# Transformer layer with mixed attention branches, gated feed-forward and key-value memory

A Trainium2 kernel in Tile, and a series of changes to it. Each change is traced through the code, then its result is given.

Weights stream through `order` as chunks: `dma_one` loads a chunk, `split_one` splits it into a float32r high and low part, and `next_chunk` hands the pair out by position. `project` and `project_t` accumulate three products per block on PE in `accp` banks and pass each finished bank to a `done` function. Side work such as norms, attention heads and pooling windows lives in generators on `Lanes`; each `next_chunk` after the first steps every lane once, so Python control flow sets the order in which instructions are issued. Scratch is carved by `Carve` out of 128 by 4096 fp32 slabs that share the tag `big`. The framework follows the reads and writes of each tile and places the semaphore waits between engines.

## The inputs

The reference program's inputs, by name, type and shape:

~~~text
x: float32 [1, 256, 2048]
w_in: float32 [1, 2048, 5400]
w_out: float32 [1, 2048, 2048]
norm_mix: float32 [1, 2048]
norm_ffn: float32 [1, 2048]
q_gain: float32 [1, 64]
k_gain: float32 [1, 64]
cmp_pos: float32 [1, 2, 32, 64]
cmp_w1: float32 [1, 2, 2048, 64]
cmp_w2: float32 [1, 2, 64, 64]
rel_table: float32 [32, 8]
conv_w: float32 [1, 3, 512]
sgu_w: float32 [1, 8, 128, 128]
sgu_b: float32 [1, 8, 128]
group_gain: float32 [1, 2048]
w_ffn_gate: float32 [1, 2048, 5632]
w_ffn_up: float32 [1, 2048, 5632]
w_ffn_down: float32 [1, 5632, 2048]
p_2: float32 [1, 1, 256, 256]
positions_2: int32 [1, 256]
mix_norm_gain_2: float32 [1, 2048]
w_in_2: float32 [1, 2048, 2112]
w_pool_2: float32 [1, 4, 256, 256]
pool_scale_2: float32 [1, 1024]
q_lat_gain_2: float32 [1, 512]
kv_lat_gain_2: float32 [1, 512]
w_uq_2: float32 [1, 512, 1536]
w_ukv_2: float32 [1, 512, 2048]
q_norm_gain_2: float32 [1, 192]
k_norm_gain_2: float32 [1, 192]
w_out_2: float32 [1, 2048, 2048]
ffn_norm_gain_2: float32 [1, 2048]
w_pq_2: float32 [1, 2048, 2048]
sub_k1_2: float32 [1, 8, 128, 128]
sub_k2_2: float32 [1, 8, 128, 128]
expert_u_2: float32 [1, 16384, 2048]
expert_v_2: float32 [1, 16384, 2048]
ple_norm_gain_2: float32 [1, 2048]
w_ple_gate_2: float32 [1, 2048, 2048]
w_ple_proj_2: float32 [1, 256, 2048]
~~~

## The kernel

This version passes the check below. Parts that the changes do not touch are left out, as marked.

~~~python
import numpy as np
import concourse.bass as bass
import concourse.tile as tile
from concourse import mybir
F32 = mybir.dt.float32
F32R = mybir.dt.float32r
BF = mybir.dt.bfloat16
I32 = mybir.dt.int32
U32 = mybir.dt.uint32
AF = mybir.ActivationFunctionType
OP = mybir.AluOpType
AX = mybir.AxisListType
T = 256
D = 2048
DFF = 5632
NEG = -1.0e30
CH = 1024
GORD = [3, 2, 1, 0]
HORD = [0, 4, 1, 5, 2, 6, 3, 7]
def blocks(w):
    k, c = w.shape
    b = w.reshape(k // 128, 128, c // 128, 128).transpose(2, 0, 1, 3).reshape(-1, 8, 128, 128)
    return np.ascontiguousarray(b.transpose(0, 2, 1, 3)).reshape(-1, 128, CH)
def rows(w, n):
    k, c = w.shape
    return np.ascontiguousarray(w.reshape(k // (128 * n), n, 128, c).transpose(0, 2, 1, 3)).reshape(-1, 128, n * c)
def cols(v):
    return v.reshape(-1, 128).T
COLS = {}
CONST = {}
def rel_bucket_np(n):
    import math
    n = np.maximum(n, 0)
    nf = np.maximum(n, 1).astype(np.float32)
    large = 16 + (np.log(nf / np.float32(16)) / np.float32(math.log(64)) * np.float32(16)).astype(np.int32)
    return np.where(n < 16, n, np.minimum(large, 31))
def layout(i):
# ... lines 38 to 125 left out
    keep = {
        "ident": np.eye(128, dtype=f),
        "iota": np.tile(r.astype(f), (128, 1)),
        "sel2": (r[:, None] // 64 == np.arange(2)[None, :]).astype(f),
        "one": np.ones((128, 1), f),
        "invf": np.tile(inv, 4)[:, None],
        "inv16": np.tile(inv16.reshape(1, 64), (128, 1)),
# ... lines 133 to 137 left out
    mix = {
        "tri": (r[:, None] > r[None, :]).astype(f),
        "fut": np.where(r[:, None] >= r[None, :], f(NEG), f(0.0)).astype(f),
        "tril": (r[:, None] <= r[None, :]).astype(f),
        "flip": (r[:, None] + r[None, :] == 127).astype(f),
# ... lines 143 to 155 left out
    a["past"] = np.tile(np.where(dist < 0, f(NEG), f(0.0)).astype(f), (8, 1))
    a["cmaskb"] = np.concatenate([(r < 64).astype(f)[None, :], np.where(r >= 64, f(NEG), f(0.0)).astype(f)[None, :]], axis=1)
    return a
class Lanes:
    def __init__(self, n):
        self.lanes = [[] for _ in range(n)]
    def add(self, lane, gen):
        self.lanes[lane].append(gen)
    def step(self):
        for lane in self.lanes:
            while lane:
                try:
                    next(lane[0])
                    break
                except StopIteration:
                    lane.pop(0)
    def finish(self, which=None):
        while any(self.lanes if which is None else [self.lanes[j] for j in which]):
            self.step()
def program(tc, A, out, stage=99, dbg=None):
# ... lines 176 to 178 left out
    pool = lambda name, bufs, **k: es.enter_context(tc.tile_pool(name=name, bufs=bufs, **k))
# ... lines 180 to 184 left out
    accp = pool("accp", 4, space=bass.MemoryType.PSUM)
    bgA = pool("bgA", 2, space=bass.MemoryType.PSUM)
    bgO = pool("bgO", 1, space=bass.MemoryType.PSUM)
    bgN = pool("bgN", 1, space=bass.MemoryType.PSUM)
    dram = pool("scratch", 1, space=bass.MemoryType.DRAM)
    es.enter_context(tc.manual_schedule())
    V, S, G, PE, SP = nc.vector, nc.scalar, nc.gpsimd, nc.tensor, nc.sync
    def slab(name, dt=F32):
        return big.tile([128, 4096], dt, name=name, tag="big")
    class Carve:
        def __init__(self, name, dt=F32):
            self.t, self.n = slab(name, dt), 0
        def __call__(self, *shape, p=128):
            n = int(np.prod(shape))
            assert self.n + n <= 4096, (self.n, shape)
            v = self.t[:p, self.n:self.n + n]
            self.n += n
            if len(shape) > 1:
                names = "abcd"[:len(shape)]
                v = v.rearrange("p (%s) -> p %s" % (" ".join(names), " ".join(names)),
                                **{k: s for k, s in zip(names, shape)})
            return v
    def bank(p, name):
        return p.tile([128, 512], F32, name=name, tag="bank")
    order = []
    def add(name, first=0, last=None, F=CH):
        ap = A[name]
        for j in range(first, ap.shape[0] if last is None else last):
            order.append((ap[j], ap.shape[2]))
    def add_kout(name, nk, half):
        ap = A[name]
        for j in range(nk):
            order.append((ap[j * 128:(j + 1) * 128, half * CH:(half + 1) * CH], CH))
    add("w_aq"); add("w_av"); add("w_av1"); add("w_dqk"); add("w_dv"); add("w_cu"); add("w_cv"); add("w_b")
    add("w_out1"); add("w_out2")
    if stage > 1:
        add("w_gu")
        add_kout("w_down", 44, 0); add_kout("w_down", 44, 1)
    if stage > 2:
        add("w_lat"); add("w_uk"); add("w_uv"); add("w_pc", 0, 4); add("w_uq"); add("w_pc", 4); add("w_pool")
        add("w_o2a"); add("w_o2b")
    if stage > 3:
        add("w_pq"); add("w_u")
        add_kout("w_v", 128, 0); add_kout("w_v", 128, 1)
    if stage > 4:
        add("w_pp"); add("w_pg")
    st = dict(dma=0, split=0, cur=-1, blk=8)
    raw, hi, lo = {}, {}, {}
    def dma_one(part=1):
        j = int(st["dma"])
        if j < len(order):
            src, F = order[j]
            a, b = int(st["dma"] % 1 * F), int((st["dma"] % 1 + part) * F)
            if a == 0:
                raw[j] = rawp.tile([128, CH], F32, name="raw", tag="raw")
            SP.dma_start(raw[j][:, a:b], src[:, a:b])
            st["dma"] += part
    def split_one(part=1):
        j = int(st["split"])
        if j < len(order):
            F = order[j][1]
            a, b = int(st["split"] % 1 * F), int((st["split"] % 1 + part) * F)
            if a == 0:
                hi[j] = hip.tile([128, CH], F32R, name="whi", tag="whi")
                lo[j] = lop.tile([128, CH], F32R, name="wlo", tag="wlo")
# ... lines 250 to 257 left out
    def until(name):
        while not flags.get(name):
            lanes.step()
    def next_chunk():
        if st["cur"] >= 0:
            del hi[st["cur"]], lo[st["cur"]]
            lanes.step()
        st["cur"] += 1
        while st["split"] <= st["cur"] + 2 and st["split"] < len(order):
            split_one()
        st["blk"] = 0
        return hi[st["cur"]], lo[st["cur"]]
    def next_block():
        if st["blk"] == 8:
            next_chunk()
        j = st["blk"]
        st["blk"] += 1
        c = st["cur"]
        return hi[c][:, j * 128:(j + 1) * 128], lo[c][:, j * 128:(j + 1) * 128]
    def mm3(ps, wh, wl, xh, xl, start, stop, **k):
        PE.matmul(ps, wh, xh, start=start, stop=False, **k)
        PE.matmul(ps, wh, xl, start=False, stop=False, **k)
        PE.matmul(ps, wl, xh, start=False, stop=stop, **k)
    def project(n, kb, x, done, k0=0, lag=0, ready=None):
        xh, xl = x
        pend = []
        for j in range(n):
            ps = bank(accp, "acc")
            for k in range(kb):
                wh, wl = next_block()
                mm3(ps[:, :T], wh, wl, xh[:, k0 + k], xl[:, k0 + k], k == 0, k == kb - 1)
            pend.append((j, ps))
            while pend and (ready is None or ready() or len(pend) > 3):
                if ready is not None and not ready():
                    while not ready():
                        lanes.step()
                jj, pp = pend.pop(0)
                done(jj, pp[:, :T])
        while pend:
            while ready is not None and not ready():
                lanes.step()
            jj, pp = pend.pop(0)
            done(jj, pp[:, :T])
    def project_t(widths, n_cols, x, done):
        xh, xl = x
        ps = [bank(accp, "acc") for _ in range(2)]
        nk = sum(widths)
        k = 0
        for w in widths:
            wh, wl = next_chunk()
            for j in range(w):
                h, l = wh[:, j * n_cols:(j + 1) * n_cols], wl[:, j * n_cols:(j + 1) * n_cols]
                for tt in range(2):
                    s = slice(tt * 128, tt * 128 + 128)
                    o = ps[tt][:, :n_cols]
                    PE.matmul(o, xh[:, k, s], h, start=k == 0, stop=False)
                    PE.matmul(o, xl[:, k, s], h, start=False, stop=False)
                    PE.matmul(o, xh[:, k, s], l, start=False, stop=k == nk - 1)
                k += 1
        st["blk"] = 8
        for tt in range(2):
            done(tt, ps[tt][:, :n_cols])
# ... lines 320 to 340 left out
    keep = const.tile([128, nkeep], F32, name="keep")
    colt = const.tile([128, A["cols"].shape[1]], F32, name="colt")
    K = lambda n: keep[:, CONST[n][0]:CONST[n][0] + CONST[n][1]]
    C = lambda n, j=None: colt[:, COLS[n][0]:COLS[n][0] + COLS[n][1]] if j is None else \
        colt[:, COLS[n][0] + j:COLS[n][0] + j + 1]
    ident, iota, sel2, one = K("ident"), K("iota"), K("sel2"), K("one")
    rtok = const.tile([128, 2, 2], F32, name="rtok")
    rb = const.tile([128, T], F32, name="rb")
    sm = const.tile([128, 4, 64], F32, name="sm")
    acc_sq = const.tile([128, T], F32, name="acc_sq")
    sq = const.tile([128, 2, T], F32, name="sq")
    def rsqrt(v, y, z):
        G.tensor_scalar(y.bitcast(I32), v.bitcast(I32), -0.5, float(0x5f3759df), op0=OP.mult, op1=OP.add)
        for _ in range(3):
            G.tensor_mul(z, y, y)
            G.tensor_mul(z, z, v)
            G.tensor_scalar(z, z, -0.5, 1.5, op0=OP.mult, op1=OP.add)
            G.tensor_mul(y, y, z)
    def spread(dst, col):
        PE.transpose(dst, col.to_broadcast([128, 128]), ident)
# ... lines 361 to 380 left out
    def part(h, l, src, gain):
        if gain is None:
            S.copy(h, src)
            (G if flags.get("gates") else V).tensor_sub(l, src, h.bitcast(F32))
        else:
            S.activation(h, src, AF.Identity, scale=gain)
            V.scalar_tensor_tensor(l, src, gain, h.bitcast(F32), op0=OP.mult, op1=OP.subtract)
    def x_block(j, x, gain, xh, xl, squares=True):
        part(xh[:, j], xl[:, j], x[:, j], gain[:, j:j + 1])
        if squares:
            x_square(j, x[:, j])
    def x_square(j, b, acc=acc_sq):
        s = sq[:, j % 2]
        if j == 0:
            S.activation(acc, b, AF.Square)
        else:
            S.activation(s, b, AF.Square)
            G.tensor_add(acc, acc, s)
    def residual(gain, xh, xl):
        def done(j, ps):
            V.tensor_add(x[:, j], x[:, j], ps)
            if j:
                x_block(j - 1, x, gain, xh, xl)
        return done
    def view3(t, n=16):
        return t[:, :n * T].rearrange("p (k t) -> p k t", t=T)
    def par(t):
        return view3(t[0]), view3(t[1])
    x = view3(slab("x"))
    xh, xl = view3(slab("xh", F32R)), view3(slab("xl", F32R))
    X = (xh, xl)
    x2 = view3(slab("x2"))
    G.memset(sm, 0.0)
    S.activation(sm[:, 3, 0:1], sm[:, 3, 0:1], AF.Square)
    p = bank(bgN, "pn")
    for _ in range(40):
        PE.matmul(p[:, :128], sm[:, 0, 0:1].bitcast(BF)[:, 0:1].to_broadcast([128, 128]), sm[:, 0:1].bitcast(BF)[:, 0, :128],
                  start=True, stop=True)
    SP.dma_start(colt, A["cols"])
    loads = [(0, 2), (2, 4), (4, 8), (8, 12), (12, 16)]
    for n, (a, b) in enumerate(loads):
        SP.dma_start(x[:, a:b], A["xt"][:, a:b])
        dma_one(0.5 if n < 2 else 1)
    SP.dma_start(keep, A["keep"])
    for n, (a, b) in enumerate(loads):
        for j in range(a, b):
            x_block(j, x, C("norm_mix"), xh, xl, False)
        if n != 3:
            split_one(0.5 if n < 2 else 1)
    for j in range(0, 16, 4):
        G.tensor_mul(x2[:, j:j + 4], x[:, j:j + 4], x[:, j:j + 4])
    def x2_sum():
        for _ in range(3):
            yield
        for n in (8, 4, 2):
            V.tensor_add(x2[:, 0:n], x2[:, 0:n], x2[:, n:2 * n])
            if n == 8:
                yield
        V.tensor_add(acc_sq, x2[:, 0], x2[:, 1])
        yield
    lanes.add(0, x2_sum())
    lanes.add(0, x_norm("n1", 0))
    cA = Carve("cA")
    q, ksw, kcv, vsw = cA(4, T), cA(2, T), cA(2, T), cA(2, T)
    oa = q
    cM = Carve("cM")
    mixc = cM(A["mixc"].shape[1])
    M = lambda n: mixc[:, CONST[n][0]:CONST[n][0] + CONST[n][1]]
# ... lines 449 to 451 left out
    rq = cM(2, 12)
    zp = cM(2, 258)
    wide = cM(2, 128)
    cQ = Carve("cQ")
    sq6 = cQ(6, T)
    gtmp = sq6[:, 0:4]
    junk = sq6[:, 4:6].rearrange("p a b -> p (a b)")
    kc, vc, ksq, qs, pc, pcm = cQ(16), cQ(128, p=16), cQ(16), cQ(2, 12), cQ(2, 8, 16), cQ(4, 8)
    sgub, ln, ct = cQ(4, 128), cQ(8), cQ(2, T)
    identb, futb = cQ(64).bitcast(BF), cQ(64).bitcast(BF)
    cg, bg, widec, acc_d = cA(2, T), cA(2, T), cA(128), cA(T)
    cZ = Carve("cZ")
    w1, zz, zb, zs, zc = cZ(2, 8, 128), cZ(2, 2, T), cZ(2, 8, 34), cZ(2, 34), cZ(2)
    w2, h1 = cZ(2, 64, p=64), cZ(2, 2, 16, p=64)
    cW = Carve("cW")
    gw = cW(8, 384)
    oh, past = cW(512, p=32), cW(512, p=8)
    relt, bv = gw[:32, 0, 0:8], cW.t[:8, 512:1024]
    def bias_gen():
        while not flags.get("n1"):
            yield
        G.dma_start(oh, A["bucket"])
# ... lines 474 to 478 left out
        for _ in range(3):
            yield
        p = bank(bgA, "pa")
        PE.matmul(p[:8, :], relt, oh, start=True, stop=True)
        V.tensor_add(bv, p[:8, :], past)
        scr = dram.tile([8, 512], F32, name="scr")
# ... lines 485 to 488 left out
        for h in range(0, 8, 2):
            p = bank(bgA, "pa")
            PE.matmul(p, M("flip"), gw[:, h:h + 2, :T], start=True, stop=True)
            S.copy(bias[:, h:h + 2], p.rearrange("p (h t) -> p h t", t=T))
            yield
        for tt in range(2):
            p = bank(bgA, "pa")
            a0 = 159 - 128 * tt
            pv = p[:, :120].rearrange("p (h n) -> p h n", n=15)
            PE.matmul(pv, M("flip"), gw[:, :, a0:a0 + 225:16], start=True, stop=True)
            S.copy(cbias[:, tt, :, :15], pv)
        G.tensor_copy(identb, ident)
        G.tensor_copy(futb, M("fut"))
        yield
    def w1_gen():
        while not flags.get("n1"):
            yield
        G.dma_start(w1.rearrange("p i a e -> p (i a e)"), A["cmp1"])
        G.dma_start(w2.rearrange("p i d -> p (i d)"), A["cmp2"])
        G.tensor_copy(zb[:, :, :, 32:34], C("cpos").rearrange("p (i a h) -> p i a h", i=2, a=8))
        yield
    lanes.add(1, bias_gen())
    lanes.add(3, w1_gen())
    def pairs(fn, dst, tag, acc):
        banks = []
        def po(b):
            if not banks:
                banks.append(bank(bgO, "po"))
            return banks[0][:, b % 2 * T:b % 2 * T + T]
        def lane(j):
            for b in range(4):
                yield from fn(j, b, lambda b=b: po(b))
                n = flags[(tag, b)] = flags.get((tag, b), 0) + 1
                if n == 2:
                    S.copy(dst[:, b], po(b))
                    x_square(b, po(b), acc)
                    flags[(tag, "done", b)] = True
                while b and not flags.get((tag, "done", b - 1)):
                    yield
        return lane
    def group_norm(o, gain, h, l, c, wait=None, name=None, acc=None):
        while wait is not None and not flags.get(wait):
            yield
        if acc is None:
            acc = c[:, 0]
            for j in range(2):
                S.activation(c[:, 2 * j:2 * j + 2], o[:, 2 * j:2 * j + 2], AF.Square)
            G.tensor_add(c[:, 0:2], c[:, 0:2], c[:, 2:4])
            G.tensor_add(acc, acc, c[:, 1])
            yield
        yield
        p = bank(bgN, "pn")
        for tt in range(2):
            PE.matmul(p[:, tt:tt + 1], acc[:, tt * 128:tt * 128 + 128], one, start=True, stop=True)
        v = sm[:, 0, 2:4]
        V.tensor_scalar(v, p[:, 0:2], 1.0 / 512, 1e-6, op0=OP.mult, op1=OP.add)
        rsqrt(v, sm[:, 1, 2:4], sm[:, 2, 2:4])
        yield
        yield
        p = bank(bgN, "pn")
        for tt in range(2):
            spread(p[:, tt * 128:tt * 128 + 128], sm[:, 1, 2 + tt:3 + tt])
# ... lines 551 to 560 left out
    def a_done(j, ps):
        if j < 4:
            S.activation(sq6[:, j], ps, AF.Square)
            V.tensor_scalar(q[:, j], ps, C("q_gain"), 0.125, op0=OP.mult, op1=OP.mult)
        elif j < 6:
            S.activation(sq6[:, j], ps, AF.Square)
            V.tensor_scalar(ksw[:, j - 4], ps, C("k_gain"), None, op0=OP.mult)
        else:
            V.tensor_mul(kcv[:, j - 6], ps, rb)
    project(8, 16, X, a_done, ready=lambda: flags.get("n1"))
    def cmp_keys():
        for h in range(2):
# ... lines 573 to 579 left out
        yield
        p = bank(bgN, "pn")
        for i in range(2):
            for a in range(8):
# ... lines 584 to 606 left out
        S.activation(ksq[:, :15], p[:, :15], AF.Square)
        V.tensor_scalar(kc[:, :15], p[:, :15], C("k_gain"), None, op0=OP.mult)
        yield
        yield
        p = bank(bgN, "pn")
        PE.matmul(p[:15, :2], ksq[:, :15], sel2, start=True, stop=True)
        v, y, t = sm[:15, 0, 36:38], sm[:15, 1, 36:38], sm[:15, 2, 36:38]
# ... lines 614 to 617 left out
        yield
        p = bank(bgN, "pn")
        PE.transpose(p[:, :15], widec[:15], ident[:15, :15])
        V.tensor_mul(kc[:, :15], kc[:, :15], p[:, :15])
        yield
        flags["kc"] = True
    lanes.add(3, cmp_keys())
    def qk_norm():
        p = bank(bgN, "pn")
        for tt in range(2):
            for j in range(6):
# ... lines 629 to 640 left out
        for i in range(2):
# ... lines 642 to 644 left out
            yield
            p = bank(bgN, "pn")
            for tt in range(2):
                PE.transpose(p[:, tt * 128:tt * 128 + 128], wide[:, tt], ident)
            V.tensor_mul(ksw[:, i], ksw[:, i], p[:, :T])
            yield
        flags["qk"] = True
    lanes.add(0, qk_norm())
    def av_done(tt, ps):
        S.activation(vsw[:, tt], ps[:, :256], AF.Identity, scale=rtok[:, tt, 0:1])
        e = sm[:, 3, tt * 24:tt * 24 + 24]
        V.tensor_scalar(e, ps[:, 256:280], rtok[:, tt, 0:1], None, op0=OP.mult)
        S.activation(e, e, AF.Exp, scale=-1.0)
        V.tensor_scalar(e, e, 1.0, None, op0=OP.add)
        V.reciprocal(gate[:, tt], e)
        flags["av"] = tt == 1
    project_t([3] * 5 + [1], 280, X, av_done)
    def cmp_probs():
        while not (flags.get("kc") and flags.get("av")):
            yield
        for j in range(2):
            p = bank(bgA, "pa")
            r = slice(64 * j, 64 * j + 64)
            for tt in range(2):
                o = p[:, tt * 64:tt * 64 + 64]
                for b in range(4):
                    PE.matmul(o[:, b * 16:b * 16 + 15], q[r, b, tt * 128:tt * 128 + 128], kc[r, :15], start=True, stop=True)
                V.tensor_mul(pc[:, tt, j::2, :15], o.rearrange("p (h n) -> p h n", n=16)[:, :, :15],
                             rq[:, tt, j:8:2][:, :, None].to_broadcast([128, 4, 15]))
        P = pc[:, :, :, :15]
        G.tensor_add(P, P, cbias[:, :, :, :15])
        yield
        m, s = pcm[:, 0:2], pcm[:, 2:4]
        V.tensor_reduce(m, P, axis=AX.X, op=OP.max)
        V.tensor_sub(P, P, m[:, :, :, None].to_broadcast([128, 2, 8, 15]))
        S.activation(P, P, AF.Exp)
        yield
        V.tensor_reduce(s, P, axis=AX.X, op=OP.add)
        V.reciprocal(s, s)
        V.tensor_mul(s, s, gate[:, :, 0:24:3])
        G.tensor_mul(P, P, M("cmask").rearrange("p (t h n) -> p t h n", t=2, h=8)[:, :, :, :15])
        G.tensor_mul(P, P, s[:, :, :, None].to_broadcast([128, 2, 8, 15]))
        yield
        flags["cmp"] = True
    nt = {}
    def nsa(j, b, po):
        while not (flags.get("qk") and flags.get("av")):
            yield
        if "c" not in nt:
            nt["c"] = Carve("nsat")
        if j not in nt:
            c = nt["c"]
            nt[j] = (c(2, T), c(5, 128), c(4, 2))
        s_, pt_, ss = nt[j]
        h = 2 * b + j
        r = slice(64 * j, 64 * j + 64)
        for tt in range(2):
            ns = 128 * (tt + 1)
            u0 = 128 if tt == 0 else 0
            p = bank(bgA, "pa")
            pv = p.rearrange("p (b s) -> p b s", b=2)[:, :, :ns]
            PE.matmul(pv, q[r, b, tt * 128:tt * 128 + 128], ksw[r, :, :ns], start=True, stop=True)
            sv = s_[:, :, :ns]
            V.scalar_tensor_tensor(sv, pv, rq[:, tt, h:h + 1], bias[:, h:h + 1, u0:u0 + ns].to_broadcast([128, 2, ns]),
                                   op0=OP.mult, op1=OP.add)
            V.tensor_reduce(ss[:, 0], sv, axis=AX.X, op=OP.max)
            G.tensor_scalar(ss[:, 1], ss[:, 0], -1.0, None, op0=OP.mult)
            yield
            for i in range(2):
                S.activation(sv[:, i], sv[:, i], AF.Exp, bias=ss[:, 1, i:i + 1], accum_out=ss[:, 2, i:i + 1])
            yield
            V.reciprocal(ss[:, 3], ss[:, 2])
            V.tensor_mul(ss[:, 3], ss[:, 3], gate[:, tt, h * 3 + 1:h * 3 + 3])
            for i in range(2):
                V.tensor_scalar(sv[:, i], sv[:, i], ss[:, 3, i:i + 1], None, op0=OP.mult)
            yield
            p = bank(bgA, "pa")
            for i in range(2):
                for k in range(tt + 1):
                    PE.transpose(p[:, (i * (tt + 1) + k) * 128:(i * (tt + 1) + k) * 128 + 128],
                                 s_[:, i, k * 128:k * 128 + 128], ident)
            nn = 2 * (tt + 1)
            S.copy(pt_[:, :nn], p[:, :nn * 128].rearrange("p (a t) -> p a t", t=128))
            if not flags.get("cmp"):
                while not flags.get("cmp"):
                    yield
                for _ in range(3 * j):
                    yield
            p = bank(bgA, "pa")
            PE.transpose(p[:15, :128], pc[:, tt, h, :15], ident)
            V.tensor_copy(pt_[:15, 4], p[:15, :128])
            yield
            o = po()[r, tt * 128:tt * 128 + 128]
            PE.matmul(o, vc[:15, 64 * j:64 * j + 64], pt_[:15, 4], start=True, stop=False)
            for i in range(2):
                for k in range(tt + 1):
                    PE.matmul(o, vsw[:, k, i * 128 + j * 64:i * 128 + j * 64 + 64], pt_[:, i * (tt + 1) + k],
                              start=False, stop=(i == 1 and k == tt))
            if tt == 0:
                yield
# ... lines 745 to 747 left out
    lanes.add(2, lnsa(1))
    cD = Carve("cD")
    dq, dk, dv = cD(4, T), cD(4, T), cD(2, 512)
    od = dq
    ob = cD(4, T)
    def d_done(j, ps):
        if j < 4:
            V.scalar_tensor_tensor(dq[:, j], ps, 0.125, rb, op0=OP.mult, op1=OP.mult)
        else:
            V.tensor_mul(dk[:, j - 4], ps, rb)
    project(8, 16, X, d_done)
    def dv_done(tt, ps):
        S.activation(dv[:, tt], ps, AF.Identity, scale=rtok[:, tt, 0:1])
    project_t([2] * 8, 512, X, dv_done)
    cS = {}
    def stick(j, b, po):
        while not flags.get(("a", "done", 3)):
            yield
        if "c" not in cS:
            cS["c"] = Carve("cS")
        if j not in cS:
            c = cS["c"]
            cS[j] = (c(384), c(384), c(384))
        t1, t2, t3 = cS[j]
        h = 2 * b + j
        r = slice(64 * j, 64 * j + 64)
        pz = bank(bgA, "pa")
        PE.matmul(pz[:, 0:256], dk[r, b, 0:128], dq[r, b, :], start=True, stop=False)
        PE.matmul(pz[:, 0:128], identb, futb, start=False, stop=True)
        PE.matmul(pz[:, 256:384], dk[r, b, 128:256], dq[r, b, 128:256], start=True, stop=False)
        PE.matmul(pz[:, 256:384], identb, futb, start=False, stop=True)
        z = pz[:, :384]
        yield
        S.activation(t1, z, AF.Abs)
# ... lines 782 to 788 left out
        yield
        pt = bank(bgA, "pa")
        PE.matmul(pt[:, 0:256], M("tri"), t2[:, 0:256], start=True, stop=False)
        PE.matmul(pt[:, 128:256], M("ones"), t2[:, 256:384], start=False, stop=True)
# ... lines 793 to 795 left out
        yield
        o = po()
        PE.matmul(o[r, 0:256], dv[:, 0, h * 64:h * 64 + 64], t3[:, 0:256], start=True, stop=False)
        PE.matmul(o[r, 128:256], dv[:, 1, h * 64:h * 64 + 64], t3[:, 256:384], start=False, stop=True)
    ldone = pairs(stick, od, "d", acc_d)
    lanes.add(1, ldone(0))
    lanes.add(2, ldone(1))
    cC = Carve("cC")
    u, vt, oc, wt = cC(4, T), cC(2, 512), cC(4, T), cC(8, 128)
    G.dma_start(wt.rearrange("p h q -> p (h q)"), A["sguw"])
# ... lines 806 to 809 left out
    def u_done(j, ps):
        V.tensor_mul(u[:, j], ps, rb)
        S.activation(u[:, j], u[:, j], AF.Gelu_apprx_tanh)
    project(4, 16, X, u_done)
    def cv_done(tt, ps):
        S.activation(vt[:, tt], ps, AF.Gelu_apprx_tanh, scale=rtok[:, tt, 0:1], accum_out=ln[:, tt:tt + 1])
    project_t([2] * 8, 512, X, cv_done)
    def sgu():
        mu, va, y, z = ln[:, 0:2], ln[:, 2:4], ln[:, 4:6], ln[:, 6:8]
# ... lines 819 to 827 left out
        for b in range(4):
            p = bank(bgN, "pn")
            for j in range(2):
                for tt in range(2):
# ... lines 832 to 864 left out
    def o1_done(j, ps):
        V.tensor_add(x[:, j], x[:, j], ps)
# ... lines 867 to 893 left out
        def parts(v):
            c1 = float(np.float32(np.floor(v * 2.0 ** 11 / 2.0 ** np.ceil(np.log2(v))) / 2.0 ** 11 * 2.0 ** np.ceil(np.log2(v))))
            r1 = v - c1
            c2 = float(np.float32(np.floor(r1 * 2.0 ** 11 / 2.0 ** np.ceil(np.log2(r1))) / 2.0 ** 11 * 2.0 ** np.ceil(np.log2(r1))))
            return c1, c2, float(np.float32(v - c1 - c2))
# ... lines 899 to 927 left out
    def gu_done(j, ps):
        f, k = divmod(j, 2)
        i = f % 2
        if k == 0:
            V.tensor_mul(fg[:, i], ps, rb)
            S.activation(fg[:, i], fg[:, i], AF.Silu)
        else:
            V.tensor_mul(fu[:, i], ps, rb)
            G.tensor_mul(hblk(f), fg[:, i], fu[:, i])
    lanes.add(3, rope_tables())
    ring = slab("ring", F32R).rearrange("p (n s t) -> p n s t", s=2, t=T)
    def act_of(src):
        cnt = [0]
        def act(half, k):
            j = cnt[0] % 8
            cnt[0] += 1
            part(ring[:, j, 0], ring[:, j, 1], src(half, k), None)
            return ring[:, j, 0], ring[:, j, 1]
        return act
    act = act_of(lambda half, k: hblk(k))
    first = {}
    def gu_done2(j, ps):
        gu_done(j, ps)
        if j in (83, 85):
            n = (j - 83) // 2
            first[n] = act(0, n)
    project(88, 16, (xh, xl), gu_done2, ready=lambda: flags.get("n2"))
    xh, xl = view3(slab("xh", F32R)), view3(slab("xl", F32R))
    def blocks_gen(js, x, gain, xh, xl):
        for j in js:
            x_block(j, x, gain, xh, xl)
            if j % 2:
                yield
    def down_evac(half, ps):
# ... lines 962 to 965 left out
        if half == 0:
            lanes.add(0, g)
        else:
            for _ in g:
                pass
# ... lines 971 to 975 left out
    lanes.add(0, x_norm("n3", 3))
    cN = Carve("cN")
    qn, kn = cN(8, T), cN(8, T)
    cV = Carve("cV")
    vm, qr = cV(2, 1024), cV(4, T)
    rot = cV(128)
# ... lines 982 to 984 left out
    cm = cV(256, p=1)
    cmb = cV(128, p=1).bitcast(BF)
    G.dma_start(rot, A["rotc"])
    G.dma_start(cm, A["cmaskb"])
    G.tensor_copy(cmb, cm)
    lp = slab("lp", F32R).rearrange("p (w s k t) -> p w s k t", w=2, s=2, t=T)
    def lat_done(j, ps):
        if j == 8:
            V.tensor_mul(kr, ps, rb)
            return
        V.tensor_mul(lat[:, j], ps, rb)
        if j == 3:
            lanes.add(0, group_norm(lat[:, 0:4], C("kvlat"), lp[:, 1, 0], lp[:, 1, 1], ltmp, None, "kv"))
        if j == 7:
            lanes.add(0, group_norm(lat[:, 4:8], C("qlat"), lp[:, 0, 0], lp[:, 0, 1], ltmp, None, "ql"))
    project(9, 16, (xh, xl), lat_done, ready=lambda: flags.get("n3"))
    cP = slab("cP")
    xp = cP[:, :4 * 272].rearrange("p (k t) -> p k t", t=272)
    pa = cP[:, 4 * 272:6 * 272].rearrange("p (k t) -> p k t", t=272)
    pb = cP[:, 6 * 272:8 * 272].rearrange("p (k t) -> p k t", t=272)
    pd = cP[:, 8 * 272:8 * 272 + 512].rearrange("p (k t) -> p k t", t=T)
    sq2 = cP[:, 8 * 272 + 512:8 * 272 + 1536].rearrange("p (k t) -> p k t", t=T)
    G.memset(xp[:, :, 0:16], 0.0)
    dl = slab("dl", F32R).rearrange("p (s k t) -> p s k t", s=2, t=T)
    def window(n):
        g = GORD[n]
        w = 2 << g
        i = (n % 2) * 2
        src = xp[:, i:i + 2]
        cur, o, step = src, 0, 1
        bufs = [pa, pb]
        for lv in range(g + 1):
            nxt = bufs[lv % 2]
            m = 272 - (2 * step - 1)
            G.tensor_add(nxt[:, :, 2 * step - 1:], cur[:, :, 2 * step - 1:], cur[:, :, step - 1:272 - step])
            cur = nxt
            step *= 2
            yield
        if g:
            yield
        x0 = src[:, :, 16:]
        V.scalar_tensor_tensor(pd, cur[:, :, 16:], 1.0 / w, x0, op0=OP.mult, op1=OP.subtract)
        iv = K("inv16")[:, 16 * g:16 * g + 16][:, None, :].to_broadcast([128, 2, 16])
        t = other = bufs[(g + 1) % 2][:, :, 16:32]
        G.tensor_mul(t, cur[:, :, 16:32], iv)
        G.tensor_sub(pd[:, :, 0:16], t, x0[:, :, 0:16])
        yield
        S.copy(dl[:, 0, 2 * n:2 * n + 2], pd)
# ... lines 1033 to 1036 left out
    def pc_done(base):
        def f(j, ps):
            j += base
            V.tensor_mul(xp[:, j % 4, 16:], ps, rb)
            if j % 2:
                lanes.add(4, window(j // 2))
        return f
    def ss_mm(dst, s, rhs):
        for tt in range(2):
            PE.matmul(dst[:, tt], s[:, tt * 128:tt * 128 + 128], rhs, start=True, stop=True)
    pend_ss = []
    def uq_done(j, ps):
        s = sq2[:, j % 4]
        S.activation(s, ps, AF.Square)
        if j < 8:
            V.tensor_scalar(qn[:, j], ps, C("qn"), float(192 ** -0.5), op0=OP.mult, op1=OP.mult)
        else:
            V.tensor_scalar(qr[:, j - 8], ps, C("qr"), float(192 ** -0.5), op0=OP.mult, op1=OP.mult)
        pend_ss.append((s, 0 if j < 8 else 1, j if j < 8 else j - 8))
        if len(pend_ss) > 2:
            ss_one()
    pss = bank(bgO, "po")
    pssv = pss[:, :48].rearrange("p (k t n) -> p k t n", k=3, t=2)
    def ss_one():
        s, kind, j = pend_ss.pop(0)
        if kind == 1:
            ss_mm(pssv[:, 1, :, 2 * j:2 * j + 2], s, sel2)
        else:
            ss_mm(pssv[:, kind, :, j:j + 1], s, one)
    def rope(t, gained):
        p = bank(bgN, "pn")
        PE.matmul(p[:, :T], rot, t, start=True, stop=True)
        V.tensor_mul(rtmp, p[:, :T], cs_[:, 1])
        G.tensor_mul(t, t, cs_[:, 0])
        G.tensor_add(t, t, rtmp)
    def uk_done(j, ps):
        s = sq2[:, j % 4]
        S.activation(s, ps, AF.Square)
        V.tensor_scalar(kn[:, j], ps, C("kn"), None, op0=OP.mult)
        pend_ss.append((s, 2, j))
        if len(pend_ss) > 2:
            ss_one()
    def kr_gen():
        while not flags.get("ql"):
            yield
        s = lat[:64, 0]
        S.activation(s, kr[:64], AF.Square)
        V.tensor_scalar(krr, kr, C("kr"), None, op0=OP.mult)
        yield
        for tt in range(2):
            PE.matmul(pss[:, 48 + tt:49 + tt], s[:, tt * 128:tt * 128 + 128], one[:64], start=True, stop=True)
        while not flags.get("rope"):
            yield
        rope(krr, None)
        yield
    def uv_done(c):
        def f(tt, ps):
            S.copy(vm[:, tt, c * 512:c * 512 + 512], ps)
        return f
    until("kv")
    project(8, 4, (lp[:, 1, 0], lp[:, 1, 1]), uk_done)
    lanes.add(0, kr_gen())
    for c in range(2):
        project_t([2, 2], 512, (lp[:, 1, 0], lp[:, 1, 1]), uv_done(c))
    project(2, 16, (xh, xl), pc_done(0))
    until("ql")
    project(12, 4, (lp[:, 0, 0], lp[:, 0, 1]), uq_done)
    while pend_ss:
        ss_one()
    lanes.finish([0])
    def q_gen():
        V.tensor_copy(ssq, pssv)
        V.tensor_copy(sskr, pss[:, 48:50])
# ... lines 1110 to 1119 left out
            yield
            flags[("qr", j)] = True
    lanes.add(0, q_gen())
    mt = {}
    def mla(lane, h):
        b, j = divmod(h, 2)
        while not flags.get(("qr", b)):
            yield
        if "c" not in mt:
            mt["c"] = Carve("mlat")
        if lane not in mt:
            c = mt["c"]
            mt[lane] = (c(384), c(3, 128), c(T), c(4, 2))
        s_, pt_, rbs, ss = mt[lane]
        rq_, rk_ = rkq[:, 0], rkq[:, 1]
        r = slice(64 * j, 64 * j + 64)
        p = bank(bgN, "pn")
        for tt in range(2):
            spread(p[:, tt * 128:tt * 128 + 128], rk_[:, tt, h:h + 1])
        S.copy(rbs, p[:, :T])
        yield
        p = bank(bgA, "pa")
        for tt in range(2):
            ns = 128 * (tt + 1)
            o = p[:, tt * 128:tt * 128 + ns]
            t = slice(tt * 128, tt * 128 + 128)
            PE.matmul(o, qn[:, h, t], kn[:, h, :ns], start=True, stop=False)
            PE.matmul(o, qr[r, b, t], krr[r, :ns], start=False, stop=False)
            PE.matmul(p[:, tt * 128 + ns - 128:tt * 128 + ns], cmb[:, :128], cmb[:, 128:], start=False, stop=True)
        V.tensor_mul(s_[:, 0:128], p[:, 0:128], rbs[:, 0:128])
        V.tensor_mul(s_[:, 128:384], p[:, 128:384], rbs)
        for tt in range(2):
            sv = s_[:, tt * 128:tt * 128 + 128 * (tt + 1)]
            V.tensor_reduce(ss[:, 0, tt:tt + 1], sv, axis=AX.X, op=OP.max)
        G.tensor_mul(ss[:, 1], ss[:, 0], rq_[:, :, h])
        G.tensor_scalar(ss[:, 1], ss[:, 1], -1.0, None, op0=OP.mult)
        yield
        for tt in range(2):
            sv = s_[:, tt * 128:tt * 128 + 128 * (tt + 1)]
            S.activation(sv, sv, AF.Exp, scale=rq_[:, tt, h:h + 1], bias=ss[:, 1, tt:tt + 1], accum_out=ss[:, 2, tt:tt + 1])
        yield
        V.reciprocal(ss[:, 3], ss[:, 2])
        for tt in range(2):
            sv = s_[:, tt * 128:tt * 128 + 128 * (tt + 1)]
            V.tensor_scalar(sv, sv, ss[:, 3, tt:tt + 1], None, op0=OP.mult)
        yield
        p = bank(bgA, "pa")
        for k in range(3):
            PE.transpose(p[:, k * 128:k * 128 + 128], s_[:, k * 128:k * 128 + 128], ident)
        S.copy(pt_, p[:, :384].rearrange("p (a t) -> p a t", t=128))
        yield
        o = bank(bgO, "po")
        PE.matmul(o[:, 0:128], vm[:, 0, h * 128:h * 128 + 128], pt_[:, 0], start=True, stop=True)
        for k in range(2):
            PE.matmul(o[:, 128:256], vm[:, k, h * 128:h * 128 + 128], pt_[:, 1 + k], start=k == 0, stop=k == 1)
        part(m3[:, 0, h], m3[:, 1, h], o[:, :T], None)
        yield
    def mla_lane(lane):
        for _ in range(2 * lane):
            yield
        for h in range(lane, 8, 3):
            yield from mla(lane, h)
        flags[("mla", lane)] = True
    m3 = slab("m3", F32R).rearrange("p (s k t) -> p s k t", s=2, t=T)
    for j in range(3):
        lanes.add(j + 1, mla_lane(j))
    project(6, 16, (xh, xl), pc_done(2))
    m2 = slab("m2", F32R).rearrange("p (s k t) -> p s k t", s=2, t=T)
    def pool_done(j, ps):
        part(m2[:, 0, j], m2[:, 1, j], ps, C("pool_scale", j))
    for g in range(4):
        while flags.get("win", -1) < g:
            lanes.step()
        project(2, 2, (dl[:, 0, 2 * g:2 * g + 2], dl[:, 1, 2 * g:2 * g + 2]), lambda j, ps, g=g: pool_done(2 * g + j, ps))
    def oo_done(j, ps):
        V.tensor_add(x[:, j], x[:, j], ps)
    project(16, 8, (m2[:, 0], m2[:, 1]), oo_done)
    for j in range(3):
        until(("mla", j))
    xh, xl = view3(slab("xh", F32R)), view3(slab("xl", F32R))
    project(16, 8, (m3[:, 0], m3[:, 1]), residual(C("ffn2"), xh, xl))
    x_block(15, x, C("ffn2"), xh, xl)
# ... lines 1202 to 1206 left out
    xs = dram.tile([128, 16, T], F32, name="xs")
    G.dma_start(xs, x)
    cK = Carve("cK")
    subk, qring, eg = cK(8, 2, 128), cK(2, T), cK(2, 3, 128)
    G.dma_start(subk.rearrange("p h s n -> p (h s n)"), A["subk"])
    sc = slab("sc").rearrange("p (t h s n) -> p t h s n", t=2, h=8, s=2)
    cT = Carve("cT")
    xt_ = cT(2, T)
    cand, oh = cT(2, 16, 16), cT(2, 2, 16, 16)
    vv, ii, iif = cT(2, 2, 16), cT(2, 2, 16).bitcast(U32), cT(2, 2, 16)
    vs, ci, cf, c1, gs = cT(2, 16), cT(2, 16).bitcast(U32), cT(2, 16), cT(2, 2, 16), cT(2, 4)
    e1T, e2T, gT = sq[:, 0], sq[:, 1], acc_sq
    yh, yl = view3(slab("yh", F32R)), view3(slab("yl", F32R))
    def renorm():
        while not flags.get("n4"):
            yield
        for j in range(16):
            t = xt_[:, j % 2]
            V.tensor_mul(t, x[:, j], rb)
            part(yh[:, j], yl[:, j], t, C("ffn2", j))
            yield
        flags["y"] = True
    lanes.add(1, renorm())
    def pq_done(j, ps):
        h, s = divmod(j, 2)
        qv = qring[:, s]
        V.tensor_mul(qv, ps, rb)
        pend_sc.append((h, s))
        if len(pend_sc) > 1:
            score()
    pend_sc = []
    def score():
        h, s = pend_sc.pop(0)
        p = bank(bgA, "pa")
        for tt in range(2):
            PE.matmul(p[:, tt * 128:tt * 128 + 128], qring[:, s, tt * 128:tt * 128 + 128], subk[:, h, s], start=True, stop=True)
        S.copy(sc[:, :, h, s], p[:, :256].rearrange("p (t n) -> p t n", t=2))
        flags[("sc", h)] = flags.get(("sc", h), 0) + 1
    LOW = -3.0e38
    def top16(items):
# ... lines 1247 to 1311 left out
    QACT = (1, 4, 6)
    def gates(half):
# ... lines 1314 to 1316 left out
        Q, P = c(2, 8, 64).bitcast(BF), c(2, 8, 96).bitcast(BF)
# ... lines 1318 to 1340 left out
        def products(i):
            p = bank(bgA, "pa")
            for k in range(8):
                for g in range(3):
                    PE.matmul(p[:, k * 64:k * 64 + 64], Q[:, i, k], P[:, i, k, g * 64:g * 64 + 64], start=g == 0, stop=g == 2)
            return p
        def apply(p, t0):
            pv = p.rearrange("p (t i) -> p i t", t=8)
            for a in range(4):
                v = act_s[half * 4 + a][:, :, t0:t0 + 8]
                V.tensor_mul(v, v, pv[:, 16 * a:16 * a + 16])
# ... lines 1352 to 1368 left out
    def u_act(j, ps):
        if j % 16 == 0:
            act_s[j // 16] = view3(slab("A%d" % (j // 16)))
        S.activation(act_s[j // 16][:, j % 16], ps, AF.Gelu_apprx_tanh)
        if j % 64 == 63:
            flags[("u", j // 64)] = True
# ... lines 1375 to 1377 left out
    def load_x():
        if "x" not in xb:
            xb["x"] = view3(slab("x"))
            G.dma_start(xb["x"], xs)
# ... lines 1382 to 1396 left out
    def p_parts(pf, pl):
        yield
        yield
        for k in range(2):
            part(pl[:, 0, k], pl[:, 1, k], pf[:, k], None)
            yield
        flags["pl"] = True
    def v_evac(half, ps):
        x_ = xb["x"]
        for i, q_ in enumerate(ps):
            j = half * 8 + 2 * i
            V.tensor_add(x_[:, j:j + 2], x_[:, j:j + 2], q_)
        if half:
            lanes.add(0, blocks_gen(range(8, 16), x_, C("ple"), xb["h"], xb["l"]))
# ... lines 1411 to 1421 left out
    def pp_done(j, ps):
        S.copy(pp[:, j], ps)
    project(16, 2, (pl[:, 0], pl[:, 1]), pp_done)
    def g_done(j, ps):
        t = gt5[:, j % 4]
        V.tensor_mul(t, ps, rb)
        S.activation(t, t, AF.Sigmoid)
        V.tensor_mul(t, t, pp[:, j])
        V.tensor_add(t, t, x[:, j])
        SP.dma_start(out["x"][:, j], t)
# ... lines 1432 to 1434 left out
def kernel(**inputs):
# ... lines 1436 to 1439 left out
    A = {n: nc.dram_tensor(n, a.shape, mybir.dt.from_np(a.dtype), kind="ExternalInput").ap() for n, a in arrays.items()}
    o = nc.dram_tensor("out", (128, 16, T), F32, kind="ExternalOutput").ap()
# ... lines 1442 to 1447 left out
~~~

## The check

Each version is built for the chip and then run in the instruction-level simulator with its race detector on. The run must end, and the outputs must be finite and agree with the reference within bounds. A version can fail by a data race (a PSUM bank conflict among them), a semaphore race, a deadlock, NaN or inf, wrong values, a read of memory that it has not written, or a refusal by the build. The simulator fills memory that was never written with NaN and refuses most reads of bytes that still belong to an earlier tile. Tile gives a tile its slot at its first write; tiles of one tag take their slots in the order in which the code first writes them, while other ready work may be reordered; a deadlock over slots is found when the kernel is built.

## Change 1, to the kernel above

This one passes the check and is taken as given; a later change starts from it.

~~~diff
--- before.py
+++ after.py
@@ -192,8 +192,8 @@
     def slab(name, dt=F32):
         return big.tile([128, 4096], dt, name=name, tag="big")
     class Carve:
-        def __init__(self, name, dt=F32):
-            self.t, self.n = slab(name, dt), 0
+        def __init__(self, name, dt=F32, t=None):
+            self.t, self.n = slab(name, dt) if t is None else t, 0
         def __call__(self, *shape, p=128):
             n = int(np.prod(shape))
             assert self.n + n <= 4096, (self.n, shape)
~~~

## Change 2, on top of change 1

This one passes the check and is taken as given; some later changes start from it.

~~~diff
--- before.py
+++ after.py
@@ -221,7 +221,7 @@
         add("w_gu")
         add_kout("w_down", 44, 0); add_kout("w_down", 44, 1)
     if stage > 2:
-        add("w_lat"); add("w_uk"); add("w_uv"); add("w_pc", 0, 4); add("w_uq"); add("w_pc", 4); add("w_pool")
+        add("w_lat"); add("w_uk"); add("w_uv", 0, 2); add("w_pc", 0, 4); add("w_uq"); add("w_pc", 4); add("w_uv", 2); add("w_pool")
         add("w_o2a"); add("w_o2b")
     if stage > 3:
         add("w_pq"); add("w_u")
@@ -708,7 +708,7 @@
             V.scalar_tensor_tensor(sv, pv, rq[:, tt, h:h + 1], bias[:, h:h + 1, u0:u0 + ns].to_broadcast([128, 2, ns]),
                                    op0=OP.mult, op1=OP.add)
             V.tensor_reduce(ss[:, 0], sv, axis=AX.X, op=OP.max)
-            G.tensor_scalar(ss[:, 1], ss[:, 0], -1.0, None, op0=OP.mult)
+            V.tensor_scalar(ss[:, 1], ss[:, 0], -1.0, None, op0=OP.mult)
             yield
             for i in range(2):
                 S.activation(sv[:, i], sv[:, i], AF.Exp, bias=ss[:, 1, i:i + 1], accum_out=ss[:, 2, i:i + 1])
@@ -1019,8 +1019,7 @@
             G.tensor_add(nxt[:, :, 2 * step - 1:], cur[:, :, 2 * step - 1:], cur[:, :, step - 1:272 - step])
             cur = nxt
             step *= 2
-            yield
-        if g:
+        for _ in range((1, 2, 2, 3)[g]):
             yield
         x0 = src[:, :, 16:]
         V.scalar_tensor_tensor(pd, cur[:, :, 16:], 1.0 / w, x0, op0=OP.mult, op1=OP.subtract)
@@ -1064,7 +1063,7 @@
         else:
             ss_mm(pssv[:, kind, :, j:j + 1], s, one)
     def rope(t, gained):
-        p = bank(bgN, "pn")
+        p = bank(bgA, "pa")
         PE.matmul(p[:, :T], rot, t, start=True, stop=True)
         V.tensor_mul(rtmp, p[:, :T], cs_[:, 1])
         G.tensor_mul(t, t, cs_[:, 0])
@@ -1096,8 +1095,7 @@
     until("kv")
     project(8, 4, (lp[:, 1, 0], lp[:, 1, 1]), uk_done)
     lanes.add(0, kr_gen())
-    for c in range(2):
-        project_t([2, 2], 512, (lp[:, 1, 0], lp[:, 1, 1]), uv_done(c))
+    project_t([2, 2], 512, (lp[:, 1, 0], lp[:, 1, 1]), uv_done(0))
     project(2, 16, (xh, xl), pc_done(0))
     until("ql")
     project(12, 4, (lp[:, 0, 0], lp[:, 0, 1]), uq_done)
@@ -1126,7 +1124,7 @@
         while not flags.get(("qr", b)):
             yield
         if "c" not in mt:
-            mt["c"] = Carve("mlat")
+            mt["c"] = Carve("mlat", t=cL.t[:, :13 * T])
         if lane not in mt:
             c = mt["c"]
             mt[lane] = (c(384), c(3, 128), c(T), c(4, 2))
@@ -1151,8 +1149,7 @@
         for tt in range(2):
             sv = s_[:, tt * 128:tt * 128 + 128 * (tt + 1)]
             V.tensor_reduce(ss[:, 0, tt:tt + 1], sv, axis=AX.X, op=OP.max)
-        G.tensor_mul(ss[:, 1], ss[:, 0], rq_[:, :, h])
-        G.tensor_scalar(ss[:, 1], ss[:, 1], -1.0, None, op0=OP.mult)
+        V.scalar_tensor_tensor(ss[:, 1], ss[:, 0], -1.0, rq_[:, :, h], op0=OP.mult, op1=OP.mult)
         yield
         for tt in range(2):
             sv = s_[:, tt * 128:tt * 128 + 128 * (tt + 1)]
@@ -1168,6 +1165,8 @@
             PE.transpose(p[:, k * 128:k * 128 + 128], s_[:, k * 128:k * 128 + 128], ident)
         S.copy(pt_, p[:, :384].rearrange("p (a t) -> p a t", t=128))
         yield
+        while h >= 4 and not flags.get("uv"):
+            yield
         o = bank(bgO, "po")
         PE.matmul(o[:, 0:128], vm[:, 0, h * 128:h * 128 + 128], pt_[:, 0], start=True, stop=True)
         for k in range(2):
@@ -1184,6 +1183,8 @@
     for j in range(3):
         lanes.add(j + 1, mla_lane(j))
     project(6, 16, (xh, xl), pc_done(2))
+    project_t([2, 2], 512, (lp[:, 1, 0], lp[:, 1, 1]), uv_done(1))
+    flags["uv"] = True
     m2 = slab("m2", F32R).rearrange("p (s k t) -> p s k t", s=2, t=T)
     def pool_done(j, ps):
         part(m2[:, 0, j], m2[:, 1, j], ps, C("pool_scale", j))
~~~

## Change 3, on top of change 2

~~~diff
--- before.py
+++ after.py
@@ -1149,7 +1149,8 @@
         for tt in range(2):
             sv = s_[:, tt * 128:tt * 128 + 128 * (tt + 1)]
             V.tensor_reduce(ss[:, 0, tt:tt + 1], sv, axis=AX.X, op=OP.max)
-        V.scalar_tensor_tensor(ss[:, 1], ss[:, 0], -1.0, rq_[:, :, h], op0=OP.mult, op1=OP.mult)
+        G.tensor_mul(ss[:, 1], ss[:, 0], rq_[:, :, h])
+        G.tensor_scalar(ss[:, 1], ss[:, 1], -1.0, None, op0=OP.mult)
         yield
         for tt in range(2):
             sv = s_[:, tt * 128:tt * 128 + 128 * (tt + 1)]
~~~

The change computes the negated, scaled row maximum in `mla` with two `G` instructions instead of one `V.scalar_tensor_tensor`. Two things are to be checked: whether `ss[:, 1]` holds its final value before the `AF.Exp` activation reads it as `bias`, and whether both `G` instructions take only SBUF operands that have already been written.

In `mla`, `V.tensor_reduce(ss[:, 0, tt:tt + 1], ...)` runs for both values of `tt` and fills the two columns of `ss[:, 0]`. `G.tensor_mul` then writes `ss[:, 1]`, and `G.tensor_scalar` multiplies it by -1.0 in place. One `yield` later `S.activation` reads `bias=ss[:, 1, tt:tt + 1]`. These accesses meet in one tile, so the framework makes the product wait for V, the negation for the product, and S for the negation. Multiplying by -1.0 only flips a sign, so the bias is the same product as before the split.

The PSUM pools hold 4 + 2 + 1 + 1 banks, all eight that the Trainium skill's PSUM page counts, so the scratch over `cL.t` is SBUF. `rkq` is SBUF too: `spread` feeds its half `rk_` to `PE.transpose`, and PE cannot read PSUM. `rq_[:, :, h]` is the slice that the V instruction read at this point, so its producer is already issued. No tile is added, and each lane keeps its own `ss`.

Verdict: it passes the check.

Result: the version passed the check.

## Change 4, on top of change 2

~~~diff
--- before.py
+++ after.py
@@ -221,7 +221,7 @@
         add("w_gu")
         add_kout("w_down", 44, 0); add_kout("w_down", 44, 1)
     if stage > 2:
-        add("w_lat"); add("w_uk"); add("w_uv", 0, 2); add("w_pc", 0, 4); add("w_uq"); add("w_pc", 4); add("w_uv", 2); add("w_pool")
+        add("w_lat"); add("w_uk"); add("w_uv"); add("w_pc", 0, 4); add("w_uq"); add("w_pc", 4); add("w_pool")
         add("w_o2a"); add("w_o2b")
     if stage > 3:
         add("w_pq"); add("w_u")
~~~

The change lists all of `w_uv` before `w_pc` in `order` again, leaving the two `uv_done` projections where they are. Two things are to be checked: whether each `project` and `project_t` call from `pc_done(0)` onward receives the chunks of its own weight, and whether the total number and widths of the chunks still suit the calls that consume them.

`next_chunk` hands out chunks by the counter `st["cur"]`; no call names its weight. After `w_uk`, `order` now lists `w_uv` 0-3, `w_pc` 0-3, six chunks of `w_uq`, and `w_pc` 4-15. `uv_done(0)` takes `w_uv` 0 and 1. `project(2, 16, (xh, xl), pc_done(0))` needs 32 blocks, four chunks, and takes `w_uv` 2, 3 and `w_pc` 0, 1. `project(12, 4, ...)` takes `w_pc` 2, 3 and `w_uq` 0-3. `pc_done(2)` takes `w_uq` 4, 5 and `w_pc` 4-13, and `uv_done(1)` takes `w_pc` 14, 15. So `xp[:, 0]` is built from value weights, `qn[:, 0:4]` from pooling weights, and the second half of `vm` from pooling weights.

The list holds 4 + 4 + 6 + 12 = 26 chunks and the calls take 2 + 4 + 6 + 12 + 2 = 26, so `w_pool` onward is in step again. Eight blocks of 128 and two rows of 512 both span 1024 columns, so no unwritten column is read and no call runs short. The misfed products pass through `dl` and `m3`, and `oo_done` and `residual` add them to `x`; the output is finite and wrong.

Verdict: it gives wrong values.

Result: the version gave wrong values.

~~~text
output 0 (1, 256, 2048): relative error 1.358e+00 (under 2e-2 is asked for); farthest at (0, 121, 1747): -26.914262771606445 for 78.03350067138672
~~~

## Change 5, to the kernel above

~~~diff
--- before.py
+++ after.py
@@ -765,10 +765,14 @@
             yield
         if "c" not in cS:
             cS["c"] = Carve("cS")
+            cS["b"] = (cS["c"](64).bitcast(BF), cS["c"](64).bitcast(BF))
+            G.tensor_copy(cS["b"][0], ident)
+            G.tensor_copy(cS["b"][1], M("fut"))
         if j not in cS:
             c = cS["c"]
             cS[j] = (c(384), c(384), c(384))
         t1, t2, t3 = cS[j]
+        identb, futb = cS["b"]
         h = 2 * b + j
         r = slice(64 * j, 64 * j + 64)
         pz = bank(bgA, "pa")
~~~

The change has `stick` carve and fill its own `identb` and `futb` in `cS`, while the copies in `cQ` are still made. Two things are to be checked: whether `cS` has room for both masks and the scratch of both lanes, and whether `ident` and `M("fut")` still hold their data when `stick` copies them, ahead of its first matmul.

`Carve` asserts `self.n + n <= 4096`. The two masks take 64 + 64 fp32 columns, and each lane takes 3 x 384 = 1152, so both lanes and the masks use 128 + 2304 = 2432 columns. Each 64 fp32 columns are 128 bf16 columns after `bitcast(BF)`, the full 128 by 128 of `ident` and of `fut`, so each copy fills its whole view. `cS` remains one slab, and there is room. The copies are now its first write, one `yield` earlier than the write of `t1`; they are issued only after `("a", "done", 3)` is set, when both lanes have issued their last access to `nsat`, so that slab can release its slot.

`ident` lies in `keep`, a `const` tile that `mla` still reads in its transposes. `M("fut")` is a slice of `mixc`, which owns its columns of `cM`; `stick` itself goes on to read `M("tri")` from that same `mixc`, so the tile is live when the copy reads it. Both `G.tensor_copy` calls stand before `pz`, and the framework makes PE wait for the G writes it reads. The lane that arrives second skips the `"c"` branch and takes the same pair from `cS["b"]`. The assignment makes `identb` and `futb` local to `stick`, so its matmuls read these copies; the ones in `cQ` are read by no printed line and cost two instructions and 128 columns.

Verdict: it passes the check.

Result: the version passed the check.

## Change 6, on top of change 5

This one passes the check and is taken as given; later changes start from it.

~~~diff
--- before.py
+++ after.py
@@ -458,7 +458,6 @@
     junk = sq6[:, 4:6].rearrange("p a b -> p (a b)")
     kc, vc, ksq, qs, pc, pcm = cQ(16), cQ(128, p=16), cQ(16), cQ(2, 12), cQ(2, 8, 16), cQ(4, 8)
     sgub, ln, ct = cQ(4, 128), cQ(8), cQ(2, T)
-    identb, futb = cQ(64).bitcast(BF), cQ(64).bitcast(BF)
     cg, bg, widec, acc_d = cA(2, T), cA(2, T), cA(128), cA(T)
     cZ = Carve("cZ")
     w1, zz, zb, zs, zc = cZ(2, 8, 128), cZ(2, 2, T), cZ(2, 8, 34), cZ(2, 34), cZ(2)
@@ -497,8 +496,6 @@
             pv = p[:, :120].rearrange("p (h n) -> p h n", n=15)
             PE.matmul(pv, M("flip"), gw[:, :, a0:a0 + 225:16], start=True, stop=True)
             S.copy(cbias[:, tt, :, :15], pv)
-        G.tensor_copy(identb, ident)
-        G.tensor_copy(futb, M("fut"))
         yield
     def w1_gen():
         while not flags.get("n1"):
~~~

## Change 7, on top of change 6

~~~diff
--- before.py
+++ after.py
@@ -654,10 +654,9 @@
         S.activation(e, e, AF.Exp, scale=-1.0)
         V.tensor_scalar(e, e, 1.0, None, op0=OP.add)
         V.reciprocal(gate[:, tt], e)
-        flags["av"] = tt == 1
     project_t([3] * 5 + [1], 280, X, av_done)
     def cmp_probs():
-        while not (flags.get("kc") and flags.get("av")):
+        while not flags.get("kc"):
             yield
         for j in range(2):
             p = bank(bgA, "pa")
@@ -685,7 +684,7 @@
         flags["cmp"] = True
     nt = {}
     def nsa(j, b, po):
-        while not (flags.get("qk") and flags.get("av")):
+        while not flags.get("qk"):
             yield
         if "c" not in nt:
             nt["c"] = Carve("nsat")
~~~

The change removes the `av` flag, so at its start `cmp_probs` waits only for `kc` and `nsa` only for `qk`. Two things are to be checked: whether the writes of `gate` in `av_done` are issued before `cmp_probs` and `nsa` issue their reads of it, and whether both halves of `vsw` are written before the output matmuls in `nsa` read them.

`av_done` writes `gate[:, tt]` with `V.reciprocal(gate[:, tt], e)`. `project_t` is a plain function: after its six chunks it runs `for tt in range(2):` over `done(tt, ps[tt][:, :n_cols])` and only then returns. `def cmp_probs()` and `def nsa(j, b, po)` stand below that call, so neither generator can exist while the call's `next_chunk` steps the lanes. Any read of `gate`, `gate[:, :, 0:24:3]` in one and `gate[:, tt, h * 3 + 1:h * 3 + 3]` in the other, is therefore issued after both reciprocals. The dropped flag was already true at every such test, and it was never a hardware wait: the framework orders the V reads behind the V writes.

The same two `av_done` calls issue `S.activation(vsw[:, tt], ...)` for `tt` 0 and 1, each over all 256 columns. The output matmuls in `nsa` read `vsw[:, k, ...]` with `k` at most 1 and columns up to 128 + 64 + 64 = 256, so they read written bytes, and PE waits for S on that tile. The tests of `kc` and `qk` stay in place.

Verdict: it passes the check.

Result: the version passed the check.
